# A change to a kernel

A Trainium2 kernel in raw Bass. Each change is traced through the code before it is run; then its result is given, and at the end why.

## The inputs

From the reference program:

~~~python
D_MODEL = 1024
BATCH = 1
SEQ = 512
DEPTH = 1
HEAD_DIM = 64
RET_HEADS = 8
DSA_HEADS = 8
RET_WIDTH = RET_HEADS * HEAD_DIM
DSA_WIDTH = DSA_HEADS * HEAD_DIM
MIX_WIDTH = RET_WIDTH + DSA_WIDTH
IDX_HEADS = 8
IDX_DIM = 64
TOPK_MAX = 256
RET_CHUNK = 128
Q_BLOCK = 128
D_FF = 2816
CONV_WIDTH = 3
ROPE_THETA = 10000.0
EPS = 1e-6
IN_SIZES = (RET_WIDTH, RET_WIDTH, RET_WIDTH, RET_WIDTH,
            DSA_WIDTH, HEAD_DIM, HEAD_DIM,
            IDX_HEADS * IDX_DIM, IDX_DIM, IDX_HEADS)
IN_WIDTH = 4 * RET_WIDTH + DSA_WIDTH + 2 * HEAD_DIM + IDX_HEADS * IDX_DIM + IDX_DIM + IDX_HEADS
DEPTH_2 = 2
N_A_LAYERS = DEPTH_2 // 2
N_B_LAYERS = DEPTH_2 - N_A_LAYERS
HGRN_EXPAND = 128
HGRN_HEADS = D_MODEL // HGRN_EXPAND
HGRN_DK = HGRN_EXPAND
HGRN_DV = D_MODEL // HGRN_HEADS
HGRN_D_KEY = HGRN_HEADS * HGRN_DK
HGRN_D_VAL = HGRN_HEADS * HGRN_DV
HGRN_CHUNK = 64
NSA_HEADS = 16
NSA_KV_HEADS = 4
NSA_GROUP = NSA_HEADS // NSA_KV_HEADS
N_BRANCH = 3
CMP_BLOCK = 32
def setup_inputs(seed=0):
    out = dict(first_inputs(seed))
    for name, value in second_inputs(seed + 1).items():
        if name != "x":
            out[name + "_2"] = value
    return out
def setup_inputs(seed=0):
    import zlib
    import numpy as np
    out = dict(_drawn_inputs(seed))
    spreads = {}
    factors = {'mix_norm_post': 3.308,
     'ffn_norm_pre': 3.174,
     'ffn_norm_post': 4.669,
     'conv_b': 6.691,
     'ada_b_2': 3.399,
     'norm_mix_2': 8.0,
     'norm_ffn_2': 8.0,
     'hgrn_out_norm_2': 8.0,
     'kv_ada_b_2': 8.0,
     'kv_norm_2': 27.059,
     'nsa_k_norm_2': 25.988,
     'cmp_pos_2': 30.129,
     'nsa_q_norm_2': 27.963}
    for name, (base, spread) in spreads.items():
        noise = np.random.default_rng([zlib.crc32(name.encode()), seed]).standard_normal(out[name].shape)
        drawn = base * np.exp(spread * noise) if base else spread * noise
        out[name] = __import__('jax').numpy.asarray(drawn.astype(out[name].dtype))
    for name, factor in factors.items():
        out[name] = (out[name] * factor).astype(out[name].dtype)
    return out
~~~

## The kernel

This version passes the check below. Parts that the changes do not touch are left out, as marked.

~~~python
from contextlib import ExitStack
import numpy as np
import concourse.bass as bass
from concourse import mybir
F32 = mybir.dt.float32
F32R = mybir.dt.float32r
I8 = mybir.dt.int8
ALU = mybir.AluOpType
ACT = mybir.ActivationFunctionType
AX = mybir.AxisListType.X
P = 128
S = 512
NT = S // P
D = 1024
KT = D // P
# ... lines 16 to 18 left out
DFF = 2816
FT = DFF // P
# ... lines 21 to 64 left out
def build(nc, io, out):
    ctx = ExitStack()
    with ctx:
# ... lines 68 to 71 left out
        ps = ctx.enter_context(nc.psum_tensor("ps", [P, 8, HALF], F32))
# ... lines 73 to 76 left out
        x_hi = over("x_hi", [P, KT, S], 0)
        x_lo = over("x_lo", [P, KT, S], KT * S + 19456)
# ... lines 79 to 85 left out
        x2_lo = over("x2_lo", [P, KT, S], KT * S + 16384)
        w2_hi = over("w2_hi", [P, 3, HALF], KT * S + 20480)
        w2_lo = over("w2_lo", [P, 3, HALF], KT * S + 20480 + 3 * HALF)
        xkv_hi = over("xkv_hi", [P, KT, S], KT * S + 23552)
# ... lines 90 to 135 left out
        def plan_bank(key, bank=None, counted=True):
# ... lines 137 to 144 left out
        def open_bank(key):
            b, _, free = bank_use[key]
            if free > 0:
                nc.tensor.wait_ge(FREE[b], free)
            return ps[:, b]
# ... lines 150 to 170 left out
        def unit(key, pieces, release, release_first=None):
# ... lines 172 to 176 left out
        def arrived(eng, key, halves=(0, 1)):
# ... lines 178 to 183 left out
        def columns(w, c0, n, at=0, width=None):
# ... lines 185 to 208 left out
        ADA = [(0, j) for j in range(6)] + [(1, j) for j in range(4)] + [(2, j) for j in range(2)] \
            + [(1, 4), (1, 5)] + [(2, j) for j in range(2, 6)] + [(4, j) for j in range(4)] + [(3, j) for j in range(6)]
        ADA_N = {mj: n for n, mj in enumerate(ADA)}
# ... lines 212 to 214 left out
        ada_down = {0: ADA[10:12], 1: ADA[22:26]}
        ADA_ROWS = [mj for mj in ADA if mj not in ada_down[0] + ada_down[1]]
        def ada_unit(m, j):
            unit(("ada", m, j), columns(ADA_W[m], j * HALF, HALF), ("sem", "acc_done", ADA_N[(m, j)] + 1),
                 ("sem", "acc_half", ADA_N[(m, j)] + 1))
# ... lines 220 to 223 left out
        def plan_piece(key, last_bank=None):
# ... lines 225 to 334 left out
        H_UNITS = [("hf", 0), ("hf", 1), ("hq", 0), ("hq", 1), ("hg", 0), ("hg", 1), ("hi", 0), ("hi", 1)]
        H_PIECES = [(key, k) for key in H_UNITS for k in range(KT)]
# ... lines 337 to 340 left out
        for key in H_UNITS:
# ... lines 342 to 364 left out
        N_UNITS = [("kvc", 0), ("kvs", 0), ("kvs", 1), ("nq", 0), ("nq", 1), ("nq", 2)]
        N_WIDTH = {key: 512 if key[0] != "nq" else (384, 384, 304)[key[1]] for key in N_UNITS}
        N_PIECES = [(key, k) for key in N_UNITS for k in range(KT)]
        N_LAG = KT + 2
        for key in N_UNITS:
# ... lines 370 to 496 left out
        vec_at, at = {}, 0
# ... lines 498 to 513 left out
        MOD_READY = {m: i + 1 for i, m in enumerate(MOD_ORDER)}
# ... lines 515 to 549 left out
                evacuated(eng, ("up", i, k // 2, 2 + k % 2))
        def tok_keys(name):
            return [(u, t, (name, u, t)) for u in range(2) for t in range(NT)]
        def down_keys(i):
            return [(u, t, ("down", i, 2 * t + u)) for u in range(2) for t in range(NT)]
# ... lines 555 to 561 stand in the diff
            order = [(half, t) for half in range(2) for t in range(NT)]
            PARTS.append(order if stage in HALF_FIRST else sorted(order, key=lambda part: part[1]))
            done = STAGE_DONE[-1] if STAGE_DONE else 0
            if stage not in FOLDED:
                for n, (half, t) in enumerate(PARTS[-1]):
                    X_DONE[stage, t, half] = done + (n + 1 if stage >= 2 else t + 1)
                done += 2 * NT if stage >= 2 else NT
            STAGE_DONE.append(done)
# ... lines 570 to 573 left out
        EARLY[2] = [((H_UNITS[0], k), H_UNITS[0], k * S, S) for k in range(3)]
        EARLY[4] = [((N_UNITS[0], k), N_UNITS[0], k * S, S) for k in range(3)]
        RET_HALVINGS = HD.bit_length() - 1
        OUT_N = {"mix1": 0, "mix3": 2}
        HELD = 3
        DOWN_ORDER = [(FT - 3, 0), (FT - 3, 1), (FT - 2, 0), (FT - 1, 0), (FT - 2, 1), (FT - 1, 1)]
# ... lines 580 to 585 left out
        def _(sp):
# ... lines 587 to 607 left out
            for n, (pieces, _) in enumerate(units):
# ... lines 609 to 621 left out
        @block.gpsimd
        def _(pool):
            g = nc.gpsimd
            g.memset(ones[:, :], 1.0).then_inc(s["ones_done"], 1)
            g.memset(av_tok[:, NT], 0.0).then_inc(s["zero_done"], 1)
# ... lines 627 to 633 stand in the diff
                if (name, t) == ("rk", 0):
                    for h in range(4, RH):
                        evacuated(pool, ("index", NT - 1, h))
                pool.wait_ge(s["rope_mul"], 2 * (i + 1))
                evacuated(pool, (name, t))
# ... lines 639 to 684 left out
            filled(pool, ("nq", 2, NT - 1))
# ... lines 686 to 702 left out
        def _(act):
# ... lines 704 to 712 left out
            def x_part_ready(stage, t, half):
                if stage in FOLDED:
                    evacuated(act, part_key(stage, half, t))
                else:
                    act.wait_ge(s["x_ready_v"], X_DONE[stage, t, half])
# ... lines 718 to 788 left out
            def norm_out(i):
                if i in MIXER_NORM:
# ... lines 791 to 793 left out
                    for kt in range(KT):
                        if kt >= 2:
                            act.wait_ge(s["x0_split"], KT * MIXER_NORM[i] + kt - 1)
                        p = filled(act, ("xT", i, kt))
                        a.activation(ada_acc[:, kt % 2], p, ACT.Identity, scale=gain[:, kt:kt + 1],
                                     bias=0.0 if shift is None else shift[:, kt:kt + 1]).then_inc(free(("xT", i, kt)), 1)
# ... lines 800 to 802 left out
                if i in FFN_NORM:
# ... lines 804 to 806 left out
                    for kt in range(KT):
                        if kt >= 4:
                            act.wait_ge(s["x_split"], (KT + FT) * FFN_NORM[i] + kt - 3)
                        p = filled(act, ("xT", i, kt))
                        a.activation(ftmp[:, kt % 4], p, ACT.Identity, scale=gain[:, kt:kt + 1],
                                     bias=0.0 if shift is None else shift[:, kt:kt + 1]).then_inc(free(("xT", i, kt)), 1)
# ... lines 813 to 815 left out
                for kt in range(KT):
                    if kt >= 2:
                        act.wait_ge(s["x4_split"], kt - 1)
# ... lines 819 to 823 left out
            def weight_gated(i, k):
                if i in FOLDS:
                    act.wait_ge(s["w_gated"], FT * FOLDS.index(i) + k + 1)
# ... lines 827 to 835 left out
            def out_parts(n, name):
                for kind, i in OUT_STEPS:
                    if kind == "x":
                        p = filled(act, (name, "T", i))
                        a.activation(x_hi[:, i], p, ACT.Copy).then_inc(s["out_hi"], 1)
# ... lines 841 to 853 left out
            def up_first(i, u):
                for q in range(4):
                    buf = ftmp[:, 4 * (u % 2) + q]
                    if i == 0:
# ... lines 858 to 860 left out
                        if u < 2 and q == 0:
                            act.wait_ge(s["x_split"], KT)
# ... lines 863 to 1013 left out
            def h_result(key, k):
                name, u = key
                if name != "hf":
                    if k < 4:
# ... lines 1018 to 1020 left out
                        a.activation(dst, p, ACT.Copy if name == "hi" else ACT.Silu).then_inc(free((name, u, k)), 1)
# ... lines 1022 to 1067 left out
            for i in range(HH + 3):
# ... lines 1069 to 1077 left out
                if i >= 3:
                    p = filled(act, ("mix2", "T", i - 3))
                    a.activation(x_hi[:, i - 3], p, ACT.Copy).then_inc(s["out_hi"], 1)
# ... lines 1081 to 1175 left out
        def _(dve):
# ... lines 1177 to 1185 left out
                v.tensor_scalar(XN[i][:, t], x_tok[:, t], stat[:, 8 + t:9 + t], None, ALU.mult).then_inc(s["xn_ready"], 1)
# ... lines 1187 to 1189 left out
            def norm(i):
# ... lines 1191 to 1196 left out
                if i in MIXER_NORM:
                    for kt in range(KT):
# ... lines 1199 to 1201 left out
                        v.tensor_copy(x_hi[:, kt], ada_acc[:, kt % 2]).then_inc(s["x0_hi"], 1)
                        dve.wait_ge(s["x0_hi"], KT * MIXER_NORM[i] + kt + 1)
                        v.tensor_tensor((x2_lo if i else x0_lo)[:, kt], ada_acc[:, kt % 2], x_hi[:, kt].bitcast(F32), ALU.subtract)\
                            .then_inc(s["x0_split"], 1)
                    return
                if i in FFN_NORM:
                    for kt in range(KT):
                        evacuated(dve, ("xT", i, kt))
                        v.tensor_copy(x_hi[:, kt], ftmp[:, kt % 4]).then_inc(s["whole_done"], 1)
                        dve.wait_ge(s["whole_done"], KT * FFN_NORM[i] + kt + 1)
                        v.tensor_tensor(x_lo[:, kt], ftmp[:, kt % 4], x_hi[:, kt].bitcast(F32), ALU.subtract)\
                            .then_inc(s["x_split"], 1)
# ... lines 1214 to 1216 left out
                for kt in range(KT):
                    dve.wait_ge(s["kv_staged"], kt + 1)
                    v.tensor_copy(xkv_hi[:, kt], ada_acc[:, kt % 2]).then_inc(s["x4_hi"], 1)
                    dve.wait_ge(s["x4_hi"], kt + 1)
                    v.tensor_tensor(xkv_lo[:, kt], ada_acc[:, kt % 2], xkv_hi[:, kt].bitcast(F32), ALU.subtract).then_inc(s["x4_split"], 1)
            def split_q(kt):
                evacuated(dve, ("xT", 4, kt))
                v.tensor_copy(x_hi[:, kt], q_stage[:, kt]).then_inc(s["x4_hi"], 1)
                dve.wait_ge(s["x4_hi"], KT + kt + 1)
                v.tensor_tensor(xq_lo[:, kt], q_stage[:, kt], x_hi[:, kt].bitcast(F32), ALU.subtract).then_inc(s["x4_split"], 1)
# ... lines 1227 to 1233 left out
            def y_added(stage, t):
# ... lines 1235 to 1239 left out
                v.scalar_tensor_tensor(x_tok[:, t], STAGE_Y[stage][:, t], stat[:, 24 + t:25 + t], x_tok[:, t], ALU.mult, ALU.add)\
                    .then_inc(s["x_ready_v"], 1)
# ... lines 1242 to 1257 left out
            def gate_weights(i, k):
                for half in range(2):
                    evacuated(dve, ("ada", 2 * i - 1, 4 + half))
                g0 = next(g for g, (k0, n) in enumerate(down_groups) if k0 <= k < k0 + n)
                k0, n = down_groups[g0]
                h, at = (k - k0) // (n // 2), (k - k0) % (n // 2)
                w = in_halves(arrived(dve, ("down", i, g0), (h,)), n // 2, PIECE)[:, h, at]
                v.tensor_tensor(w, w, row[:, 1, :], ALU.mult).then_inc(s["w_gated"], 1)
# ... lines 1266 to 1276 left out
            def gated_added(stage, half, t):
                evacuated(dve, part_key(stage, half, t))
                f = slice(half * HALF, (half + 1) * HALF)
                v.tensor_tensor(x_tok[:, t, f], x_tok[:, t, f], STAGE_Y[stage][:, t, f], ALU.add).then_inc(s["x_ready_v"], 1)
            def first_half(stage, tiles):
                for n, t in enumerate(tiles):
# ... lines 1283 to 1288 left out
                    if n == len(tiles) - 1:
                        gated_added(stage, 0, t)
            def post_gate(stage, m):
# ... lines 1292 to 1294 left out
                for t in range(NT):
                    if stage in FOLDED:
# ... lines 1297 to 1318 left out
            def out_parts(n, name):
                for kind, i in OUT_STEPS:
# ... lines 1321 to 1323 left out
                    else:
                        out_weight(name, i)
                        first_half(2 * n, FIRST_HALF_AFTER.get(i, ()))
            def out_low(n, name, i):
                dve.wait_ge(s["out_hi"], KT * n + i + 1)
                p = filled(dve, (name, "T", i))
                v.tensor_tensor(x_lo[:, i], p, x_hi[:, i].bitcast(F32), ALU.subtract).then_inc(free((name, "T", i)), 1)
            def out_weight(name, i):
                w = arrived(dve, (name, i // 4), ((i % 4) // 2,))
                low(((name, i // 4), i % 4), w[:, (i % 4) * PIECE:(i % 4 + 1) * PIECE])
# ... lines 1334 to 1339 stand in the diff
                acc = ada_held(m, j)
                if k == 0:
                    if n >= 2 and (m, j) in ADA_ROWS and ADA_ROWS.index((m, j)) >= 2:
                        filled(dve, ("ada",) + ADA_ROWS[ADA_ROWS.index((m, j)) - 2])
                    step(v.tensor_scalar(acc, w[:, 0], c_act[:, 0:1], None, ALU.mult))
                    return
                if k == 4:
                    dve.wait_ge(s["acc_half"], n + 1)
                else:
                    after()
                ins = v.scalar_tensor_tensor(acc, w[:, k], c_act[:, k:k + 1], acc, ALU.mult, ALU.add)
                if k == 3:
                    ins.then_inc(s["acc_half"], 1)
                elif k < KT - 1:
                    step(ins)
                else:
                    ins.then_inc(s["acc_done"], 1)
# ... lines 1357 to 1366 left out
            def ada_columns(i):
                dve.wait_ge(s["columns_in"], i + 1)
                p = ps[:, bank_use["xT", 2 * i + 2, KT - 1][0], (NT - 1) * P:]
                after()
                for n, (m, j) in enumerate(ada_down[i]):
                    ada_column(m, j, p[:, 4 * n:4 * n + 4], s["columns_out"] if n + 1 == len(ada_down[i]) else None)
                dve.wait_ge(s["columns_out"], i + 1)
                after()
                for m, j in ada_down[i]:
                    ada_gain(m, j)
            def ada_column(m, j, p, done):
                dst = mod[:, m, 1, 4 * j:4 * j + 4] if j < 2 else mod[:, m, 0, 4 * (j - 2):4 * (j - 1)]
                ins = v.tensor_tensor(dst, p, vec[:, BIAS + 24 * m + 4 * j:BIAS + 24 * m + 4 * j + 4], ALU.add)
                if done is None:
# ... lines 1381 to 1392 left out
            def low(key, src, to=w_lo, hi=w_hi):
# ... lines 1394 to 1399 left out
                v.tensor_tensor(to[:, n % depth, 0:width], src, hi[:, n % depth, 0:width].bitcast(F32), ALU.subtract).then_inc(s["lo_done"], 1)
# ... lines 1401 to 1403 left out
            def up_taps(i, u, tiles):
                for q in tiles:
# ... lines 1406 to 1427 left out
            def ffn(i):
                for u in range(FFN_UNITS):
# ... lines 1430 to 1438 left out
                    for mj in ada_after.get((i, u - 2), []):
                        ada_out(*mj)
                    for mj in ada_after.get((i, u), []):
                        ada_sum(*mj)
# ... lines 1443 to 1451 left out
                for u in (FFN_UNITS - 2, FFN_UNITS - 1):
                    for mj in ada_after.get((i, u), []):
                        ada_out(*mj)
                up_gated(i, FFN_UNITS - 1)
                for k in (FT - 2, FT - 1):
                    hid_ready(dve, i, k)
                for g, (k0, n) in enumerate(down_groups):
                    w = arrived(dve, ("down", i, g), (0,))
                    for k in range(k0, k0 + n):
                        if k == k0 + n // 2:
                            arrived(dve, ("down", i, g), (1,))
                        low(("down", i, k), in_halves(w, n // 2, PIECE)[:, (k - k0) // (n // 2), (k - k0) % (n // 2)],
                            *((w3_lo, w3_hi) if k == FT - 1 else (w_lo, w_hi)))
                        for kk in range(FT - HELD, FT) if k == FT - HELD else (k,) if 2 <= k < FT - HELD else ():
# ... lines 1466 to 1473 stand in the diff
                v.tensor_tensor(lo, hid[:, k], hi.bitcast(F32), ALU.subtract).then_inc(s["x_split"], 1)
            def rope(src, t, a, b, heads, read=None, elsewhere=False):
                cos, sin, nsin = [rope_t[:, i, t] for i in range(3)]
                sv = src.rearrange("p (h q d) -> p h q d", h=heads, q=2)
                av = a.rearrange("p (h q d) -> p h q d", h=heads, q=2)
# ... lines 1479 to 1487 left out
                if read is None:
# ... lines 1489 to 1545 left out
            def roped(k, t):
# ... lines 1547 to 1552 left out
                if name == "kk":
                    step(v.tensor_copy(av_tok[:, t], p[:, 64:128]))
                    step(v.tensor_scalar(iw[:, t], p[:, 192:200], (RH * HD) ** -0.5, None, ALU.mult))
                    for j, c in enumerate((0, 128)):
# ... lines 1557 to 1944 left out
        def _(pe):
            mm = nc.tensor.matmul
            tr = nc.tensor.transpose
            def keep_busy(b, n, t=0):
                for _ in range(n):
                    tr(b[:, t * P:(t + 1) * P], ident, ident)
            pe.wait_ge(s["ident_in"], 16)
            def vec_turn():
                pe.wait_ge(s["vec_rows_in"], 16 * len(VEC_ROWS))
                b = open_bank("vec")
                tr(b[:, 0:64], vec_rows, ident[0:64, 0:64]).then_inc(full("vec"), 1)
            def other_rows():
                pe.wait_ge(s["rows_in"], ROWS_IN)
                b = open_bank("vec2")
# ... lines 1959 to 1963 left out
            def turn(src, key):
                b = open_bank(key)
# ... lines 1966 to 1968 left out
            BUSY = {0: (15, 0, 0, 0), 1: (0, 26, 0, 0), 2: (0, 12, 4, 0), 3: (0, 0, 0, 0), 4: (0, 0, 0, 0), 5: (0, 0, 0, 0)}
            def norm(i):
                banks = [open_bank(("xT", i, kt)) for kt in range(4)]
                def tiles(t, kts):
                    for kt in kts:
                        ins = tr(banks[kt][:, t * P:(t + 1) * P], XN[i][:, t, kt * P:(kt + 1) * P], ident)
                        if t == NT - 1:
                            ins.then_inc(full(("xT", i, kt)), 1)
                for t in range(2):
                    keep_busy(banks[0], BUSY[i][t], t)
                    pe.wait_ge(s["xn_ready"], NT * i + t + 1)
                    tiles(t, range(4))
                if i == 0:
                    vec_turn()
                banks += [open_bank(("xT", i, kt)) for kt in range(4, KT)]
                for t in range(2):
                    tiles(t, range(4, KT))
                for t in range(2, NT):
                    keep_busy(banks[0], BUSY[i][t], t)
                    pe.wait_ge(s["xn_ready"], NT * i + t + 1)
                    tiles(t, range(KT))
            def norm_of_banks_freed_late(i):
                held, banks, last = i // 2 - 1, {}, NT - 1
                def opened(kts):
                    for kt in kts:
                        banks[kt] = open_bank(("xT", i, kt))
                def tiles(t, kts):
                    for kt in kts:
                        ins = tr(banks[kt][:, t * P:(t + 1) * P], XN[i][:, t, kt * P:(kt + 1) * P], ident)
# ... lines 1998 to 2029 stand in the diff
                    if t == 0:
                        pe.wait_ge(s["lo_done"], i + 1)
                    hi, lo = [w[:, i % 2, 0:2 * n].rearrange("p (k n) -> p k n", k=2) for w in (wh, wl)]
                    c = slice(t * P, (t + 1) * P)
                    if q == 0:
                        bs[t] = open_bank(bank_keys[t])
                    for k in range(2):
                        b = bs[t][:, 0:n]
                        mm(b, x_hi[:, 2 * q + k, c], hi[:, k], start=((q, k) == (0, 0)), stop=False)
                        mm(b, x_hi[:, 2 * q + k, c], lo[:, k], start=False, stop=False)
                        ins = mm(b, xl[:, 2 * q + k, c], hi[:, k], start=False, stop=((q, k) == (3, 1)))
# ... lines 2041 to 2046 left out
            def ada_row(m, j):
                pe.wait_ge(s["acc_done"], ADA_N[(m, j)] + 1)
                pe.wait_ge(s["ones_done"], 1)
                b = open_bank(("ada", m, j))
                if j < 4:
                    ada_sums(m, j, b).then_inc(full(("ada", m, j)), 1)
                else:
                    mm(b, ones[:, :], ada_held(m, j), start=True, stop=True).then_inc(full(("ada", m, j)), 1)
            def ada_sums(m, j, b, at=0):
                for k in range(4):
                    ins = mm(b[:, at + k:at + k + 1], ada_held(m, j)[:, k * P:(k + 1) * P], ones[:, 0:1], start=True, stop=True)
                return ins
            def ffn(i):
                for u in range(FFN_UNITS):
                    keys = [("up", i, u, j) for j in range(4)]
                    bs = [None] * 4
# ... lines 2063 to 2079 stand in the diff
                            first, last = (q, k) == (0, 0), (q, k) == (3, 1)
                            mm(bs[j], wh[:, k, c], x_hi[:, 2 * q + k], start=first, stop=False)
                            mm(bs[j], wh[:, k, c], x_lo[:, 2 * q + k], start=False, stop=False)
                            ins = mm(bs[j], wl[:, k, c], x_hi[:, 2 * q + k], start=False, stop=last)
                            if last and j < 3:
                                ins.then_inc(full(keys[j]), 1)
                        if q < 3:
                            ins.then_inc(s["piece_done"], 1)
                    ins.then_inc(full(keys[3]), 1)
                    for mj in ada_after.get((i, u - 1), []):
                        ada_row(*mj)
                for mj in ada_after.get((i, FFN_UNITS - 1), []):
                    ada_row(*mj)
                bs = [None] * 8
                steps = [(k, t, half) for k in range(FT - HELD) for t in range(NT) for half in range(2)]
                steps += [(k, t, half) for k, t in DOWN_ORDER for half in range(2)]
                steps += [(k, t, half) for t in (2, 3) for half in range(2) for k in range(FT - HELD, FT)]
                for k, t, half in steps:
                    n = split_at[("down", i, k)]
                    if (t, half) == (0, 0):
                        pe.wait_ge(s["lo_done"], n + 1)
                        pe.wait_ge(s["x_split"], (KT + FT) * i + KT + k + 1)
# ... lines 2102 to 2104 left out
                    if k == 0:
                        bs[2 * t + half] = open_bank(("down", i, 2 * t + half))
                    b = bs[2 * t + half]
                    wh, wl = (w3_hi[:, 0], w3_lo[:, 0]) if k == FT - 1 else (w_hi[:, n % 2], w_lo[:, n % 2])
                    mm(b, hh[:, c], wh[:, f], start=(k == 0), stop=False)
                    mm(b, hh[:, c], wl[:, f], start=False, stop=False)
                    ins = mm(b, hl[:, c], wh[:, f], start=False, stop=(k == FT - 1))
                    if k == FT - 1:
# ... lines 2113 to 2115 left out
            def att_scores(name, j, pairs=(0, 1)):
                unit_of, n_units, _, _ = ATT[name]
                for i in [4 * j + 2 * pair for pair in pairs if 4 * j + 2 * pair < n_units]:
                    pair = [unit_of(i + q) for q in range(2)]
                    banks = [open_bank((name, "S", i + q)) for q in range(2)]
                    for q in range(2):
                        mm(banks[q][:, 0:pair[q]["n"]], pair[q]["q"], pair[q]["k"], start=True, stop=True)\
                            .then_inc(full((name, "S", i + q)), 1)
            def attention(name, turn_half, ahead=0):
                unit_of, n_units, (L, PB, PT, OT), base = ATT[name]
                for j in range(n_units // 4 + 2):
                    if j >= ahead:
                        att_scores(name, j)
                    for i in range(4 * j - 4, 4 * j):
                        if 0 <= i < n_units:
# ... lines 2131 to 2135 left out
                            b = ps[:, bank_use[key][0]] if second else open_bank(key)
# ... lines 2137 to 2141 left out
                    if j >= 3 and j % 2:
                        g = (j - 3) // 2
                        last = g == n_units // 8 - 1
                        if last:
                            turn_half(range(2))
                        b = open_bank((name, "B", g))
# ... lines 2148 to 2151 left out
                        if last:
                            turn_half(range(2, 4))
                    for i in (4 * j - 4, 4 * j - 2):
# ... lines 2155 to 2157 left out
                        b = open_bank((name, "O", i // 8)) if i % 8 == 0 else ps[:, bank_use[name, "O", i // 8][0]]
# ... lines 2159 to 2162 left out
                        for c in range(nb):
                            for q in range(2):
                                ins = mm(b[rows_of(q), slot * P:(slot + 1) * P], pair[q]["v"](c), PT[:, (i + q) % 4, c * P:(c + 1) * P],
# ... lines 2166 to 2168 left out
            def out_gemm(name, src, wait):
                keep_busy(open_bank((name, 0, 0)), 8)
                bs = [None] * NT
                gemm_piece(name, 0, 0, bs)
# ... lines 2173 to 2181 left out
            def piece_gemm(name, done=0, bs=None):
                for u in range(2):
                    if u or not done:
                        bs = [None] * NT
# ... lines 2186 to 2190 left out
            def index_scores(t, i):
# ... lines 2192 to 2197 left out
                banks = [open_bank(("index", t, h)) for h in (i - 1, i)]
                for h, b in zip((i - 1, i), banks):
                    r = rows_of(h % 2)
                    mm(b[:, 0:(t + 1) * P], T1["iq"][r, h // 2, t * P:(t + 1) * P], T1["kk"][r, 1, 0:(t + 1) * P],
                       start=True, stop=True).then_inc(full(("index", t, h)), 1)
            for k, q in P1_PIECES:
                name = P1_ORDER[k]
                if (k, q) == (0, 0):
                    keep_busy(open_bank((name, 0)), 14)
                if k == 0:
                    pe.wait_ge(s["x0_split"], 2 * q + 2)
                if q == 0:
                    bs = [None] * NT
                scores = (lambda i, t=q + 1: index_scores(t, i)) if k == INDEX_UNIT and q < NT - 1 else None
                split_piece(name, q, [(name, t) for t in range(NT)], bs, sum(c for _, c in P1[name]), x0_lo, w0_hi, w0_lo, beside=scores)
                if (k, q) == (0, 2):
                    other_rows()
                if k and P1_ORDER[k - 1] in ROPED:
# ... lines 2216 to 2221 left out
                    b = open_bank((before, "T", q))
# ... lines 2223 to 2229 left out
            for t in range(NT - 1):
                b = open_bank(("ret_kv", t))
                for g in range(4):
                    c = slice(g * P, (g + 1) * P)
                    ins = mm(b[:, c], rk_tok[:, t, c], rv_tok[:, t, c], start=True, stop=True)
# ... lines 2235 to 2238 left out
            for g in range(RH // 2):
                banks = [open_bank(("ret_s", 2 * g + q)) for q in range(2)]
                for m in range(NT):
                    c = slice(m * P, (m + 1) * P)
                    for q in range(2):
                        ins = mm(banks[q][:, c], T1["rk"][rows_of(q), g, c], T1["rq"][rows_of(q), g, c], start=True, stop=True)
# ... lines 2245 to 2248 left out
            obs = [open_bank(("ret_o", t)) for t in range(NT)]
            for h in range(RH):
                f = slice(h * HD, (h + 1) * HD)
                pe.wait_ge(s["decayed"], h + 1)
                for t in range(NT):
                    if t:
                        mm(obs[t][:, f], T1["rq"][:, h // 2, t * P:(t + 1) * P], ret_R[:, t - 1, f], start=True, stop=False)
                    ins = mm(obs[t][:, f], ret_sT[h][:, t * P:(t + 1) * P], rv_tok[:, t, f], start=(t == 0), stop=True)
# ... lines 2257 to 2272 left out
            def lev_products(lv, g):
# ... lines 2274 to 2282 left out
                open_bank(("lev", lv, g))
                if lv >= 5:
                    c = 1 << lv
                    for j in range(2):
                        for at in range(0, S, 2 * c):
                            r = at % P
                            ins = mm(ps[r:r + c, 4 + 2 * (g % 2) + j, at + c:at + 2 * c], HK[:, 2 * g + j, at:at + c],
                                     HQ[:, 2 * g + j, at + c:at + 2 * c], start=True, stop=True)
                    ins.then_inc(full(("lev", lv, g)), 1)
                    return
                for j in range(2):
                    for at in range(0, S, 32):
# ... lines 2295 to 2314 stand in the diff
                        else:
                            ins = mm(bs[j], x[:, k, c], w, start=start, stop=stop)
                    if k == KT - 1:
                        ins.then_inc(full((name, u, j)), 1)
                if k < KT - 1:
                    ins.then_inc(s["piece_done"], 1)
                after_piece = KT * H_UNITS.index(key) + k - LEV_FROM
                if after_piece >= 0:
                    lev_products(*LEV_GROUPS[after_piece])
            for lv, g in LEV_GROUPS[len(H_PIECES) - LEV_FROM:]:
                lev_products(lv, g)
            for u in range(2):
                for t in range(NT):
                    evacuated(pe, ("hi", u, t))
            for i in range(HH + 3):
                if i < HH:
# ... lines 2331 to 2334 left out
                    b = open_bank(("far", h, 0))
                    mm(b[:, 0:P], K[:, 0], Q[:, 1], start=True, stop=True)
                    mm(b[:, P:2 * P], K[:, 2], Q[:, 3], start=True, stop=True).then_inc(full(("far", h, 0)), 1)
                    b = open_bank(("far", h, 1))
                    mm(b[:, 0:P], k8[:, h], Q[:, 2], start=True, stop=True)
                    mm(b[:, P:2 * P], k8[:, h], q8[:, h], start=True, stop=True)
                    mm(b[:, 2 * P:3 * P], K[:, 1], Q[:, 2], start=True, stop=True)
                    mm(b[:, 3 * P:4 * P], K[:, 1], q8[:, h], start=True, stop=True).then_inc(full(("far", h, 1)), 1)
                if 1 <= i <= HH:
# ... lines 2344 to 2349 left out
                    b = open_bank(("ho", h))
                    for t in range(NT):
                        for m in range(t + 1):
                            w = diag[:, h, t * P:(t + 1) * P] if m == t else far[:, h % 4, FAR_AT[m, t]:FAR_AT[m, t] + P]
                            ins = mm(b[:, t * P:(t + 1) * P], w, v_tok[:, m, h * P:(h + 1) * P], start=(m == 0), stop=(m == t))
# ... lines 2355 to 2360 left out
                    if i > HH:
                        gemm_piece("mix2", 0, i - HH - 1, mix2_banks)
                    evacuated(pe, ("ho", i - 3))
                    turn(lambda t: v_tok[:, t, (i - 3) * P:(i - 2) * P], ("mix2", "T", i - 3))
            piece_gemm("mix2", 2, mix2_banks)
# ... lines 2366 to 2387 stand in the diff
                        else:
                            ins = mm(bs[j][:, 0:m], x[:, k, c], w, start=start, stop=stop)
                    if k == KT - 1:
                        ins.then_inc(full((name, u, j)), 1)
                if k < KT - 1:
# ... lines 2393 to 2396 left out
            for t in range(NT):
                pe.wait_ge(s["rope2_done"], t + 1)
                b = open_bank(("kT", t))
# ... lines 2400 to 2402 left out
            def cmp_first(kv, n):
                w = arrived(pe, ("cmp1", kv)).rearrange("p (r n) -> p r n", r=16)
                b = open_bank(("cmp1", kv, n))
                for r in range(16):
                    ins = mm(b[:, 0:4 * NCMP], w[:, r, n * P:(n + 1) * P], win[:, kv, r].rearrange("p h i -> p (h i)"),
                             start=(r == 0), stop=(r == 15))
                ins.then_inc(full(("cmp1", kv, n)), 1)
            def cmp_second():
# ... lines 2411 to 2414 left out
                b = open_bank("cmp2")
                for kv in range(2):
                    for kh in range(NSA_KV):
                        for n in range(2):
                            ins = mm(b[0:NCMP, kv * 256 + kh * HD:kv * 256 + (kh + 1) * HD], h1[:, kv, n, kh], w2_sb[:, kv, n, :],
                                     start=(n == 0), stop=(n == 1))
                ins.then_inc(full("cmp2"), 1)
            def cmp_turn():
                pe.wait_ge(s["cmp_tok"], 1)
                b = open_bank("cmpT")
# ... lines 2425 to 2427 left out
            def q_turn(i, parts=(0, 1), idle=0):
                for n in parts:
                    b = open_bank(("nT", i, n))
                    keep_busy(b, idle)
# ... lines 2432 to 2439 left out
            def cmp_scores(i):
# ... lines 2441 to 2444 left out
                b = open_bank(("cS", i))
                for g in range(4):
                    ins = mm(b[:, g * P:(g + 1) * P], qn_t[:, kp * 4 + g, t * P:(t + 1) * P],
# ... lines 2448 to 2465 left out
            for i in range(len(GROUPS) + 2):
# ... lines 2467 to 2470 left out
                if 1 <= i <= len(GROUPS):
                    pe.wait_ge(s["cmp_p"], i)
                    pe.wait_ge(s["keys_zero"], 1)
                    b = open_bank(("cT", i - 1))
# ... lines 2475 to 2516 left out
~~~

## The check

Each version is built for the chip and then run in the instruction-level simulator with its race detector on. The run must end, and the outputs must be finite and agree with the reference within bounds. A version can fail by a data race, a semaphore race, a deadlock, NaN or inf, wrong values, a read of memory that it has not written, or a refusal by the build. The simulator fills memory that was never written with NaN and refuses most reads of bytes that still belong to an earlier tile.

## Change 1, to the kernel above

~~~diff
--- before.py
+++ after.py
@@ -555,7 +555,7 @@
         STAGE_KEYS = [tok_keys("mix1"), down_keys(0), tok_keys("mix2"), down_keys(1), tok_keys("mix3"), down_keys(2)]
         STAGE_Y = [y1, yf, y2, yf, y3, yf]
         HALF_FIRST = (0, 2, 4)
-        FOLDED = (5,)
+        FOLDED = (3, 5)
         FOLDS = [stage // 2 for stage in FOLDED]
         PARTS, X_DONE, STAGE_DONE = [], {}, []
         for stage in range(6):
@@ -627,7 +627,10 @@
             def load_row(src, i, n):
                 pool.dma_start(row[:, i, :], src.partition_broadcast(P)).then_inc(s["row_in"], 16)
             def load_gate(m):
-                pool.wait_ge(s["x_ready_v"], STAGE_DONE[m])
+                if m in FOLDED:
+                    pool.wait_ge(s["w_gated"], FT)
+                else:
+                    pool.wait_ge(s["x_ready_v"], STAGE_DONE[m])
                 pool.dma_start(row[:, m % 2, :], io["ada_b_2"][m, 2 * D:3 * D].partition_broadcast(P)).then_inc(s[f"gate_row_in{m % 2}"], 16)
             for i, (name, t) in enumerate([(name, t) for name in ROPED if name != "kk" for t in range(NT)]):
                 n = NT * ROPED.index(name) + t
@@ -1334,6 +1337,14 @@
             def ada_sum(m, j):
                 for k in range(KT):
                     ada_term(m, j, k)
+            def ada_share(i, g, at):
+                held = ada_down.get(i, [])
+                if at >= 2 and g < len(held):
+                    for k in (0, 1) if at == 2 else (2, 3, 4):
+                        ada_term(*held[g], k)
+                if at == 0 and 1 <= g <= len(held):
+                    for k in (5, 6, 7):
+                        ada_term(*held[g - 1], k)
             def ada_term(m, j, k):
                 n = ADA_N[(m, j)]
                 w = arrived(dve, ("ada", m, j), (k // 4,)).rearrange("p (k n) -> p k n", k=KT)
@@ -1466,8 +1477,7 @@
                             hid_low(i, kk)
                         if i in FOLDS and k + 2 < FT:
                             gate_weights(i, k + 2)
-                    for mj in ada_down.get(i, [])[g:g + 1]:
-                        ada_sum(*mj)
+                        ada_share(i, g, k - k0)
             def hid_low(i, k):
                 dve.wait_ge(s["hid_hi"], FT * i + k + 1)
                 hi, lo = hid_parts(k)
@@ -1998,32 +2008,40 @@
                         if t == last:
                             ins.then_inc(full(("xT", i, kt)), 1)
                 def ready(t):
-                    keep_busy(banks[7], BUSY[i][t], t)
+                    keep_busy(banks[0], BUSY[i][t], t)
                     pe.wait_ge(s["xn_ready"], NT * i + t + 1)
+                def column_sums(n):
+                    if n >= len(ada_down[held]):
+                        return
+                    mj = ada_down[held][n]
+                    pe.wait_ge(s["acc_done"], ADA_N[mj] + 1)
+                    ins = ada_sums(*mj, banks[7], last * P + 4 * n)
+                    if n + 1 == len(ada_down[held]):
+                        ins.then_inc(s["columns_in"], 1)
                 opened((7, 0, 1, 2))
                 ready(0)
-                tiles(0, (7, 0, 1, 2))
+                tiles(0, (0, 1, 2))
+                column_sums(0)
                 opened((3, 4))
                 tiles(0, (3, 4))
+                column_sums(1)
                 ready(1)
-                tiles(1, (7, 0, 1, 2, 3, 4))
+                tiles(1, (0, 1, 2, 3, 4))
+                column_sums(2)
                 opened((5,))
                 tiles(0, (5,))
                 tiles(1, (5,))
+                column_sums(3)
                 ready(2)
-                tiles(2, (7, 0, 1, 2, 3, 4, 5))
-                for n, mj in enumerate(ada_down[held]):
-                    pe.wait_ge(s["acc_done"], ADA_N[mj] + 1)
-                    keep_busy(banks[0], 2, last)
-                    ins = ada_sums(*mj, banks[7], last * P + 4 * n)
-                ins.then_inc(s["columns_in"], 1)
+                tiles(2, (0, 1, 2, 3, 4, 5))
                 opened((6,))
                 for t in range(last):
                     tiles(t, (6,))
                 ready(last)
                 tiles(last, range(7))
                 pe.wait_ge(s["columns_out"], held + 1)
-                tiles(last, (7,))
+                for t in range(NT):
+                    tiles(t, (7,))
             def split_piece(key, qs, bank_keys, bs, n, xl=x_lo, wh=w_hi, wl=w_lo, order=None, beside=None):
                 for q, t in order or [(qs, t) for t in range(NT)]:
                     i = split_at[(key, q)]
@@ -2063,17 +2081,24 @@
                     for q in range(4):
                         n = split_at[("up", i, u, q)]
                         if (u, q) == (0, 0):
-                            keep_busy(open_bank(keys[0]), 12)
+                            keep_busy(open_bank(keys[0]), 6)
                         pe.wait_ge(s["lo_done"], n + 1)
                         if u == 0 and q:
                             pe.wait_ge(s["x_split"], (KT + FT) * i + 2 * q + 2)
                         wh, wl = [w[:, n % 2].rearrange("p (k n) -> p k n", k=2) for w in (w_hi, w_lo)]
                         steps = [(j, k) for j in range(4) for k in range(2)]
                         if (u, q) == (0, 0):
-                            steps = [(j, k) for k in range(2) for j in range(4)]
+                            steps = [(j, 1) for j in range(4)]
+                            pe.wait_ge(s["whole_done"], KT * i + 1)
+                            for j in range(4):
+                                bs[j] = open_bank(keys[j])
+                                mm(bs[j], wh[:, 0, j * P:(j + 1) * P], x_hi[:, 0], start=True, stop=False)
+                                mm(bs[j], wl[:, 0, j * P:(j + 1) * P], x_hi[:, 0], start=False, stop=False)
+                            pe.wait_ge(s["x_split"], (KT + FT) * i + 1)
+                            for j in range(4):
+                                mm(bs[j], wh[:, 0, j * P:(j + 1) * P], x_lo[:, 0], start=False, stop=False)
+                            pe.wait_ge(s["x_split"], (KT + FT) * i + 2)
                         for j, k in steps:
-                            if (u, q) == (0, 0) and j == 0:
-                                pe.wait_ge(s["x_split"], (KT + FT) * i + k + 1)
                             if (q, k) == (0, 0):
                                 bs[j] = open_bank(keys[j])
                             c = slice(j * P, (j + 1) * P)
@@ -2295,20 +2320,28 @@
                         r, c = at % P, slice(at, at + 32)
                         ins = mm(ps[r:r + 32, 4 + 2 * (g % 2) + j, c], HK[:, 2 * g + j, c], HQ[:, 2 * g + j, c], start=True, stop=True)
                 ins.then_inc(full(("lev", lv, g)), 1)
-            keep_busy(open_bank((*H_UNITS[0], 0)), 12)
+            keep_busy(open_bank((*H_UNITS[0], 0)), 6)
             for key, k in H_PIECES:
                 name, u = key
                 n = split_at[(key, k)]
                 pe.wait_ge(s["lo_done"], n + 1)
-                pe.wait_ge(s["x0_split"], KT + k + 1)
                 hi, lo = w2_hi[:, n % 3], w2_lo[:, n % 3]
                 if k == 0:
                     bs = [None] * 4
+                at_once = ((hi, x_hi, True, False), (lo, x_hi, False, False), (hi, x2_lo, False, True))
+                if (key, k) == H_PIECES[0]:
+                    pe.wait_ge(s["x0_hi"], KT + 1)
+                    for j in range(4):
+                        bs[j] = open_bank((name, u, j))
+                        mm(bs[j], hi[:, j * P:(j + 1) * P], x_hi[:, 0], start=True, stop=False)
+                        mm(bs[j], lo[:, j * P:(j + 1) * P], x_hi[:, 0], start=False, stop=False)
+                    at_once = at_once[2:]
+                pe.wait_ge(s["x0_split"], KT + k + 1)
                 for j in range(4):
-                    if k == 0:
+                    if bs[j] is None:
                         bs[j] = open_bank((name, u, j))
                     c = slice(j * P, (j + 1) * P)
-                    for w, x, first, last in ((hi, x_hi, True, False), (lo, x_hi, False, False), (hi, x2_lo, False, True)):
+                    for w, x, first, last in at_once:
                         start, stop = first and k == 0, last and k == KT - 1
                         if name in ("hq", "hf"):
                             ins = mm(bs[j], w[:, c], x[:, k], start=start, stop=stop)
@@ -2366,22 +2399,30 @@
             norm(3)
             ffn(1)
             norm_of_banks_freed_late(4)
-            keep_busy(open_bank((*N_UNITS[0], 0)), 12)
+            keep_busy(open_bank((*N_UNITS[0], 0)), 6)
             for key, k in N_PIECES:
                 name, u = key
                 n = split_at[(key, k)]
                 pe.wait_ge(s["lo_done"], n + 1)
-                pe.wait_ge(s["x4_split"], (KT if name == "nq" else 0) + k + 1)
                 m = N_WIDTH[key]
                 hi, lo = w2_hi[:, n % 3, 0:m], w2_lo[:, n % 3, 0:m]
                 xh, xl = (x_hi, xq_lo) if name == "nq" else (xkv_hi, xkv_lo)
                 if k == 0:
                     bs = [None] * 4
+                at_once = ((hi, xh, True, False), (lo, xh, False, False), (hi, xl, False, True))
+                if (key, k) == N_PIECES[0]:
+                    pe.wait_ge(s["x4_hi"], 1)
+                    for j in range(4):
+                        bs[j] = open_bank((name, u, j))
+                        mm(bs[j], hi[:, j * P:(j + 1) * P], xkv_hi[:, 0], start=True, stop=False)
+                        mm(bs[j], lo[:, j * P:(j + 1) * P], xkv_hi[:, 0], start=False, stop=False)
+                    at_once = at_once[2:]
+                pe.wait_ge(s["x4_split"], (KT if name == "nq" else 0) + k + 1)
                 for j in range(4):
-                    if k == 0:
+                    if bs[j] is None:
                         bs[j] = open_bank((name, u, j))
                     c = slice(j * P, (j + 1) * P)
-                    for w, x, first, last in ((hi, xh, True, False), (lo, xh, False, False), (hi, xl, False, True)):
+                    for w, x, first, last in at_once:
                         start, stop = first and k == 0, last and k == KT - 1
                         if name == "kvc":
                             ins = mm(bs[j], w[:, c], x[:, k], start=start, stop=stop)
~~~

### Trace

1. The hunks, in order.
- H1: `FOLDED` becomes (3, 5), so `FOLDS` = [1, 2]; touches `X_DONE`, `STAGE_DONE`, `x_ready_v`, `w_gated`.
- H2: `load_gate(m)` waits `w_gated >= FT` for `m in FOLDED`, then DMAs into `row[:, m % 2]`.
- H3, H4: `ada_share` spreads `ada_term` k = 0..7 over down pieces; touches `acc_half`, `acc_done`, `step`/`after`.
- H5: `norm_of_banks_freed_late`: `keep_busy` moves to `banks[0]`, column sums go early into `banks[7]`, all kt = 7 transposes go last.
- H6: PE `ffn` first piece: `x_hi[:, 0]` matmuls start on `whole_done`.
- H7: first H piece starts on `x0_hi >= KT + 1`.
- H8: first N piece starts on `x4_hi >= 1`.

2. H1 counts. Stages 0, 1: done 4, 8. Stage 2: 16. Stage 3 folded: 16. Stage 4: 24. Stage 5: 24. Before, the list was 4, 8, 16, 24, 32, 32. `X_DONE` is built from the same loop, and `post_gate` branches on `stage in FOLDED`. The body of that branch (1297 to 1318) is left out, as is any stage-5-only handling of `x_tok`.

3. `w_gated`. `gate_weights` increments once per k. ffn(1) gives 1..22, ffn(2) gives 23..44. ACT waits `FT * FOLDS.index(i) + k + 1`: i = 1, k = 0 is 1; i = 2, k = 21 is 44. The printed loop issues k + 2 for k = 0..19, that is 2..21; k = 0, 1 must come from the left-out lines 1443 to 1451. With `FOLDS` = [2] the passing code reached 22 that way, so 2 + 20 = 22 fits.

4. `evacuated(dve, ("ada", 2 * i - 1, 4 + half))`: i = 1 gives (1, 4), (1, 5). These stand at ADA positions 12, 13 and are in `ADA_ROWS`. Whether they are summed and evacuated before the down loop of ffn(1) depends on `ada_after`, which is left out. They come well before (4, ·) at positions 18..21, and `ada_down[1]` = ADA[22:26] = (3, 0..3) is summed inside ffn(1). `acc_done` counts in ADA order, so 12 and 13 are summed before that point.

5. H2. Which m does `load_gate` take? It indexes `ada_b_2[m]` and `STAGE_DONE[m]`, and gate rows use `row[:, m % 2]`. `gate_weights` reads `row[:, 1, :]` for m = 1 and m = 3. Gate m replaces the row of gate m − 2, used by stage m, which explains `STAGE_DONE[m]`. For m = 3 the previous reader of `row[:, 1]` is now `gate_weights(1, k)`, and its last increment brings `w_gated` to 22. The wait `w_gated >= FT` = 22 therefore orders the DMA write after all 22 reads. The ACT waits on the same semaphore take single DVE increments in queue order, so each value has one meaning. m = 0 and 1 wait 4 and 8, unchanged; m = 2 waits 16, unchanged.

6. Does any other wait use `STAGE_DONE[3]`? It now equals 16, met at the end of stage 2. A wait that relied on it to protect `yf` or `x_tok` would weaken. No printed wait other than the one in `load_gate` names `STAGE_DONE`; other such waits would be in left-out lines.

7. H3/H4 by hand. `down_groups` is left out; `(i % 4)` pieces and `n // 2` halves suggest groups of up to 4, and FT = 22. With n = 4: at = 2 issues k 0, 1; at = 3 issues 2, 3, 4; at = 0 of g + 1 issues 5, 6, 7. held has 2 (i = 0) or 4 (i = 1) entries, so g = 0..3 need n = 4 and g = 4 must exist. If an early group had n = 2, k = 0..4 would never be issued and `acc_half` would fall short; the printed lines do not fix the sizes. For i = 2, held is empty and nothing is issued. Order over units: (g, 5..7) precede (g + 1, 0..1), so `acc_done` rises in ADA order.

8. Read-after-write on `acc`. k = 0 uses `step`, k = 1 calls `after()`, k = 2 in the next piece calls `after()`, k = 3 increments `acc_half`, k = 4 waits `acc_half >= n + 1` and steps, k = 5 calls `after()`. `after()` is left out; if intervening ops step, it waits for a later step on the in-order DVE queue, which still covers the earlier one. The chain holds.

9. Deadlock over weight slots? The ada unit's slot is now released half a group later (`acc_done` at at = 0 of g + 1). At the top of g + 1, DVE waits `arrived(("down", i, g + 1), (0,))` before k = 5..7. If that load waits for `acc_done` of ada unit g, and not only for its `acc_half`, the cycle closes. The order is likely down g, ada g, down g + 1; down g + 1 reuses a slot older than ada g unless the ring has depth 1. For i = 0 the second half of down g + 1 is waited at at = 2, after the release; for i = 1 `gate_weights(i, k + 2)` already waits for it at at = 0, before `ada_share` issues k = 5..7. Ring depth and order are in left-out lines.

10. H5, PSUM bank 7 of the list. Column sums write columns 384 + 4n with `start=True`, single matmuls, no accumulation. DVE `ada_columns` reads them after `columns_in`, incremented on the last matmul; the Trainium skill, "TensorE: Matmul & The Clock Gate", states matmuls end in program order. PE writes to `banks[7]` after `columns_in` now come only after `columns_out >= held + 1`. `keep_busy` moved to `banks[0]`, so no dummy transpose hits the bank during DVE reads. `keep_busy(banks[0], n, t)` writes slot t before `tiles(t, ...)` overwrites it: t = 1 (12) precedes `tiles(1, (0..4))`, t = 2 (4) precedes `tiles(2, ...)`. `full` for kt = 7 fires at t = 3, the last write. `XN` readiness for all t was waited earlier. Can `column_sums(0)` block evacuations? It waits `acc_done`, produced in the DVE down loop earlier in DVE program order, so no cycle.

11. H6. `whole_done >= KT * i + 1` marks the copy `x_hi[:, 0]`, counted `KT * FFN_NORM + kt + 1`. DVE's subtract reads `x_hi[:, 0]` concurrently, read against read in SBUF. `x_lo[:, 0]` waits `x_split >= 30i + 1`, k = 1 waits `30i + 2`. `bs[j]` is opened in the new block, and steps (j, 1) have first = False. Each bank gets one `start=True`, and four separate banks are used. Three products for k = 0 are kept.

12. H7. `x0_hi >= 9` is kt = 0 of the second mixer norm (`KT * 1 + 1`), matching `x0_split >= KT + k + 1`. The first piece is ("hf", 0), whose orientation is `mm(bs[j], w[:, c], x[:, k])`, the same as the new lines. The remaining triple has first = False, and stop = False at k = 0. Later keys reset `bs` at k = 0 and open on `None`.

13. H8. `x4_hi >= 1` is the copy into `xkv_hi[:, 0]`. The first key is "kvc", width 512, weight as lhsT over the full bank; orientation agrees. `xkv_lo` waits `x4_split >= 1`.

14. Weighing. No printed line shows a fault. The riskiest new access is the DMA into `row[:, 1]` in `load_gate(3)`, closed by `pool.wait_ge(s["w_gated"], FT)`; next is the early write to `banks[7]`, closed by `columns_out`. Open risk lies in the left-out stage-3 folded path, where norm 4 now follows a folded stage, and in the group sizes and ring depth. The forecast is a pass.

Verdict before the run: it passes the check (chance of passing: 62 in 100).

### Result

The version passed the check.

## Why change 1 passed

A near version failed with a data race:

~~~text
PsumBankConflict: PSUM bank conflict (core 0): DVE READ(ps) and the earlier PE WRITE(ps) both use PSUM bank 7, partitions 0-31, and nothing orders them: the earlier instruction is PE instruction #3096 and engine DVE is only synchronized with PE instructions through #3071.
Prior Instruction I-12669 :  PE Matmult wait:S[xn_ready]>=11 out=[dt.float32@ps_set+3840:[[4096, 128], [1, 128]]] in=[dt.float32@small_set:[[1152, 128], [1, 128]], dt.float32@arena_set+2944:[[28160, 128], [1, 128]]] start_tensor_calc=True stop_tensor_calc=True is_transpose=True tile_size=(128, 128) tile_position=(0, 0) 
[cut]
~~~

From that version to this one:

~~~diff
--- before.py
+++ after.py
@@ -2009,5 +2009,5 @@
                             ins.then_inc(full(("xT", i, kt)), 1)
                 def ready(t):
-                    keep_busy(banks[7], BUSY[i][t], t)
+                    keep_busy(banks[0], BUSY[i][t], t)
                     pe.wait_ge(s["xn_ready"], NT * i + t + 1)
                 def column_sums(n):
@@ -2021,5 +2021,5 @@
                 opened((7, 0, 1, 2))
                 ready(0)
-                tiles(0, (7, 0, 1, 2))
+                tiles(0, (0, 1, 2))
                 column_sums(0)
                 opened((3, 4))
@@ -2027,5 +2027,5 @@
                 column_sums(1)
                 ready(1)
-                tiles(1, (7, 0, 1, 2, 3, 4))
+                tiles(1, (0, 1, 2, 3, 4))
                 column_sums(2)
                 opened((5,))
@@ -2034,5 +2034,5 @@
                 column_sums(3)
                 ready(2)
-                tiles(2, (7, 0, 1, 2, 3, 4, 5))
+                tiles(2, (0, 1, 2, 3, 4, 5))
                 opened((6,))
                 for t in range(last):
@@ -2041,5 +2041,6 @@
                 tiles(last, range(7))
                 pe.wait_ge(s["columns_out"], held + 1)
-                tiles(last, (7,))
+                for t in range(NT):
+                    tiles(t, (7,))
             def split_piece(key, qs, bank_keys, bs, n, xl=x_lo, wh=w_hi, wl=w_lo, order=None, beside=None):
                 for q, t in order or [(qs, t) for t in range(NT)]:
~~~

The weak spot is PSUM `banks[7]` in `norm_of_banks_freed_late`. The change moves `column_sums` early. For i = 2, `ada_down[0]` has two entries, so `columns_in` fires at `column_sums(1)`, before `ready(1)`. DVE's `ada_columns` may read the bank from then on.

The near version kept writing there. Its `wait:S[xn_ready]>=11` is `NT * i + t + 1` with i = 2, t = 2. Offset 3840 = 7·512 + 256 is the kt = 7 transpose of `tiles(2, (7, 0, 1, 2, 3, 4, 5))`. That transpose is 25 PE instructions after the last sum (12 + 6 + 2 + 4 + 1), matching #3096 − #3071. So the reader is likely `ada_column`, ordered only by `columns_in`.

The write covers columns 256..383 and the read starts at 384. The rule comes from the Trainium skill, "PSUM — Partial Sum Buffer", and the message agrees: two engines on one bank × quadrant collide even at disjoint columns.

Before the change, that transpose preceded the `columns_in` increment, so DVE's wait covered it. This version moves `keep_busy` to `banks[0]`, drops 7 from the t = 0, t = 1 and t = 2 lists, and issues `tiles(t, (7,))` only after `pe.wait_ge(s["columns_out"], held + 1)`. The i = 4 call has the same exposure without these lines (not run).

On a chip. No chip run of this version is shown, and a pass in the simulator leaves that open.

The trace in hindsight. Step 10 decided it: after `columns_in`, PE touches `banks[7]` only behind `columns_out`, and `keep_busy` left that bank. Step 14 ranked this second, behind `load_gate(3)`.

A false statement stands in step 14: "the early write to `banks[7]`, closed by `columns_out`". The early sums are ordered by the `FREE` wait in `open_bank` through `opened((7, 0, 1, 2))`. `columns_out` orders the late kt = 7 transposes after DVE's reads. Step 9 also misstates the delay of the slot release: `acc_done` moves from the end of group g to the end of piece at = 0 of group g + 1, which is one piece of four later, not half a group.

Steps 2, 3, 4, 6, 7, 8 and 9 rested on left-out lines, and step 5 guessed which stage uses gate row m. The simulator pass settles the doubts on the folded stage 3 path, `ada_after`, `STAGE_DONE[3]`, group sizes and ring depth.

To carry over. When a matmul result and its "ready" increment move earlier in the PE stream, list every later PE write to that PSUM bank, warm-up transposes and other columns included. Check that each one waits for the reading engine's completion semaphore.
